# A change to a kernel

A Trainium2 kernel in raw Bass. Each change is traced through the code before it is run; then its result is given, and at the end why.

## The inputs

From the reference program:

~~~python
D_MODEL = 1024
BATCH = 1
SEQ = 1024
DEPTH = 1
MIX_WIDTH = D_MODEL
ATTN_HEADS = 8
HEAD_DIM = 64
ATTN_WIDTH = ATTN_HEADS * HEAD_DIM
CONV_WIDTH = MIX_WIDTH - ATTN_WIDTH
CONV_KERNEL = 31
IN_COLS = 3 * ATTN_WIDTH + 2 * CONV_WIDTH
Q_BLOCK = 128
PEER_HEADS = 8
PEER_KEY_DIM = 128
PEER_HALF = PEER_KEY_DIM // 2
N_KEYS = 128
N_EXPERTS = N_KEYS * N_KEYS
PEER_TOPK = 16
PEER_CHUNK = 128
EPS = 1e-6
kernel_name = "hymba_sbattn_conformer_peer"
_drawn_inputs = setup_inputs
def setup_inputs(seed: int = 0) -> dict:
    key = jax.random.key(seed)
    ks = jax.random.split(key, 16)
    f32 = jnp.float32
    n = lambda k, shape, s: (jax.random.normal(k, shape, f32) * s)
    gain = lambda k, shape: 1.0 + 0.01 * jax.random.normal(k, shape, f32)
    return {
        "x": jax.random.normal(ks[0], (BATCH, SEQ, D_MODEL), f32),
        "norm_mix_g": gain(ks[1], (DEPTH, D_MODEL)),
        "w_in": n(ks[2], (DEPTH, D_MODEL, IN_COLS), D_MODEL ** -0.5),
        "q_norm_g": gain(ks[3], (DEPTH, HEAD_DIM)),
        "k_norm_g": gain(ks[4], (DEPTH, HEAD_DIM)),
        "attn_out_g": gain(ks[5], (DEPTH, ATTN_WIDTH)),
        "conv_w": n(ks[6], (DEPTH, CONV_KERNEL, CONV_WIDTH), CONV_KERNEL ** -0.5),
        "conv_b": n(ks[7], (DEPTH, CONV_WIDTH), 0.01),
        "conv_ln_g": gain(ks[8], (DEPTH, CONV_WIDTH)),
        "conv_ln_b": n(ks[9], (DEPTH, CONV_WIDTH), 0.01),
        "w_out": n(ks[10], (DEPTH, MIX_WIDTH, D_MODEL), MIX_WIDTH ** -0.5),
        "norm_ffn_g": gain(ks[11], (DEPTH, D_MODEL)),
        "peer_wq": n(ks[12], (DEPTH, D_MODEL, PEER_HEADS * PEER_KEY_DIM), D_MODEL ** -0.5),
        "peer_k1": n(ks[13], (DEPTH, PEER_HEADS, N_KEYS, PEER_HALF), PEER_HALF ** -0.5),
        "peer_k2": n(ks[14], (DEPTH, PEER_HEADS, N_KEYS, PEER_HALF), PEER_HALF ** -0.5),
        "peer_u": n(jax.random.fold_in(ks[15], 0), (DEPTH, N_EXPERTS, D_MODEL), D_MODEL ** -0.5),
        "peer_v": n(jax.random.fold_in(ks[15], 1), (DEPTH, N_EXPERTS, D_MODEL), PEER_HEADS ** -0.5),
    }
def setup_inputs(seed=0):
    import zlib
    import numpy as np
    out = dict(_drawn_inputs(seed))
    spreads = {}
    factors = {'norm_mix_g': 3.718,
     'q_norm_g': 6.516,
     'k_norm_g': 7.229,
     'attn_out_g': 23.767,
     'conv_b': 13.901,
     'conv_ln_g': 33.823,
     'conv_ln_b': 34.447,
     'norm_ffn_g': 21.361}
    for name, (base, spread) in spreads.items():
        noise = np.random.default_rng([zlib.crc32(name.encode()), seed]).standard_normal(out[name].shape)
        drawn = base * np.exp(spread * noise) if base else spread * noise
        out[name] = __import__('jax').numpy.asarray(drawn.astype(out[name].dtype))
    for name, factor in factors.items():
        out[name] = (out[name] * factor).astype(out[name].dtype)
    return out
~~~

## The kernel

This version passes the check below. Parts that the changes do not touch are left out, as marked.

~~~python
import numpy as np
import concourse.bass as bass
from concourse import mybir
F32 = mybir.dt.float32
BF16 = mybir.dt.bfloat16
I32 = mybir.dt.int32
U32 = mybir.dt.uint32
ALU = mybir.AluOpType
ACT = mybir.ActivationFunctionType
AXX = mybir.AxisListType.X
P = 128
SEQ, D = 1024, 1024
CHUNKS = SEQ // P
KT_D = D // P
HEADS, HD = 8, 64
AW = HEADS * HD
CW = D - AW
AB = AW // P
CB = CW // P
TAPS = 31
HALO = TAPS - 1
COLS = 3 * AW + 2 * CW
BANK = 512
PH, TOPK, NKEYS = 8, 16, 128
HALF = 64
ROWS = PH * TOPK
EPS = 1e-6
# ... lines 28 to 34 stand in the diff
DIAGS = 8
SPREAD = TOPK + 1
# ... lines 37 to 43 left out
ATT_END = ATT0 + ATT_STEP * (HEADS - 1) + ATT_USE
UNITS = 2 * HEADS
# ... lines 46 to 49 left out
MIX, MIX_SLOTS = ATT_END + 6, 16
# ... lines 51 to 69 left out
def row_of(c, e):
    return ROWS * c + e
def hold(eng, sem, value, passed):
    eng.wait_ge(sem, value)
    eng.sem_inc(passed, 1)
# ... lines 75 to 85 left out
    def tile(self, name, shape, dt):
        size = int(np.prod(shape[1:])) * (2 if dt == BF16 else 4)
        t = self.nc.alloc_sbuf_tensor_at(name, list(shape), dt, offset=self.at)
        self.at += (size + 31) // 32 * 32
        return t
def build(nc, x, norm_mix_g, w_in, q_norm_g, k_norm_g, attn_out_g, conv_w, conv_b, conv_ln_g,
          conv_ln_b, w_out, norm_ffn_g, peer_wq, peer_k1, peer_k2, peer_u, peer_v, out):
    keep = Map(nc, nc.sbuf_base)
    ident = keep.tile("ident", [P, P], F32)
    ident_b = keep.tile("ident_b", [P, P], BF16)
    mask = keep.tile("mask", [P, P], BF16)
    kT = keep.tile("kT", [P, AB, SEQ], F32)
    vals = keep.tile("vals", [P, CHUNKS, AW], F32)
    keys_T = keep.tile("keys_T", [P, PH, NKEYS], F32)
    NVEC = KT_D + 4 * CB + 2
# ... lines 101 to 103 left out
    w_kept = keep.tile("w_kept", [P, KT_D, D], F32)
    actT = keep.tile("actT", [P, KT_D, P], F32)
    qT = keep.tile("qT", [P, AB, P], F32)
    conv_in = keep.tile("conv_in", [P, CB, HALO + P], F32)
    acc = keep.tile("acc", [P, CB, P], F32)
    h_res = keep.tile("h_res", [P, D], F32)
    g_ffn = keep.tile("g_ffn", [P, D], F32)
# ... lines 111 to 117 left out
    wo_sb = late.tile("wo_sb", [P, KT_D, D], F32)
# ... lines 119 to 130 left out
    g_q = vec[:, NVEC - 2:NVEC - 1]
    g_k = vec[:, NVEC - 1:NVEC]
    qT_spill = nc.dram_tensor("qT_spill", [CHUNKS, P, AW], F32, kind="Internal").ap()
    hT_spill = nc.dram_tensor("hT_spill", [P, CB, HALO + SEQ], F32, kind="Internal").ap()
    psum = nc.alloc_psum_tensor("psum", [P, 8, BANK], F32)
    S = Shared()
    S.ident = ident
    S.actT = actT
    S.keys_T = keys_T
    S.counting = counting
    S.h_res = h_res
    S.g_ffn = g_ffn
    S.hn_next = hn_next
    S.stat = stat
    S.gate_sum = gate_sum
    S.log_keep = log_keep
    S.relu_z = relu_z
    S.attT = actT
    S.experts = experts
    S.gates = gates
    S.dots = dots
    S.row_in = {kind: [nc.alloc_semaphore(f"{kind}_in{n}") for n in range(RING[kind])] for kind in "uv"}
    S.early_in = [nc.alloc_semaphore(f"early_in{n}") for n in range(EARLY_RING)]
    S.dotted = nc.alloc_semaphore("dotted")
    W = Scratch(log_keep[1][:, :].rearrange("p (h t) -> p h t", t=P), log_keep[0][:, 0:PH * CANDS],
                [r[:, :] for r in relu_z], top_v, top_i, best_v, best_i)
    S.q_in = nc.alloc_semaphore("q_in")
    S.c_in = nc.alloc_semaphore("c_in")
    S.wo_loaded = nc.alloc_semaphore("wo_loaded")
    S.tapped = nc.alloc_semaphore("tapped")
    S.conv_T = nc.alloc_semaphore("conv_T")
    S.bn_done = nc.alloc_semaphore("bn_done")
    S.ln_done = nc.alloc_semaphore("ln_done")
    S.ln_eps = nc.alloc_semaphore("ln_eps")
    S.ln_rooted = nc.alloc_semaphore("ln_rooted")
    S.ln_recip = nc.alloc_semaphore("ln_recip")
    S.cn_done = nc.alloc_semaphore("cn_done")
    S.cT_ready = nc.alloc_semaphore("cT_ready")
    S.swished = nc.alloc_semaphore("swished")
    S.z_ready = nc.alloc_semaphore("z_ready")
    S.abs_done = nc.alloc_semaphore("abs_done")
    S.exp_done = nc.alloc_semaphore("exp_done")
    S.ln_done1 = nc.alloc_semaphore("ln_done1")
    S.relu_done = nc.alloc_semaphore("relu_done")
    S.summed = nc.alloc_semaphore("summed")
    S.stick = nc.alloc_semaphore("stick")
    S.att_done = nc.alloc_semaphore("att_done")
    S.att_T = nc.alloc_semaphore("att_T")
    S.att_copied = nc.alloc_semaphore("att_copied")
    S.attended = nc.alloc_semaphore("attended")
    S.o_squared = nc.alloc_semaphore("o_squared")
    S.o_meaned = nc.alloc_semaphore("o_meaned")
    S.o_rooted = nc.alloc_semaphore("o_rooted")
    S.o_recip = nc.alloc_semaphore("o_recip")
    S.o_normed = nc.alloc_semaphore("o_normed")
    S.o_T = nc.alloc_semaphore("o_T")
    S.o_copied = nc.alloc_semaphore("o_copied")
    S.wq_loaded = nc.alloc_semaphore("wq_loaded")
    S.g_loaded = nc.alloc_semaphore("g_loaded")
    S.x_in = nc.alloc_semaphore("x_in")
    S.mixed = nc.alloc_semaphore("mixed")
    S.h_done = nc.alloc_semaphore("h_done")
    S.h_squared = nc.alloc_semaphore("h_squared")
    S.h_meaned = nc.alloc_semaphore("h_meaned")
    S.h_rooted = nc.alloc_semaphore("h_rooted")
    S.h_recip = nc.alloc_semaphore("h_recip")
    S.h_normed = nc.alloc_semaphore("h_normed")
    S.h_T = nc.alloc_semaphore("h_T")
    S.h_copied = nc.alloc_semaphore("h_copied")
    S.queried = nc.alloc_semaphore("queried")
    S.queries_copied = nc.alloc_semaphore("queries_copied")
    S.scored = nc.alloc_semaphore("scored")
    S.top8 = nc.alloc_semaphore("top8")
    S.index8 = nc.alloc_semaphore("index8")
    S.replaced = nc.alloc_semaphore("replaced")
    S.top16 = nc.alloc_semaphore("top16")
    S.index16 = nc.alloc_semaphore("index16")
    S.top_floated = nc.alloc_semaphore("top_floated")
    S.cand_done = nc.alloc_semaphore("cand_done")
    S.best8 = nc.alloc_semaphore("best8")
    S.bindex8 = nc.alloc_semaphore("bindex8")
    S.breplaced = nc.alloc_semaphore("breplaced")
    S.best16 = nc.alloc_semaphore("best16")
    S.bindex16 = nc.alloc_semaphore("bindex16")
    S.split = nc.alloc_semaphore("split")
    S.split_i = nc.alloc_semaphore("split_i")
    S.split_t = nc.alloc_semaphore("split_t")
    S.split_j = nc.alloc_semaphore("split_j")
    S.matched = nc.alloc_semaphore("matched")
    S.picked = nc.alloc_semaphore("picked")
    S.folded = nc.alloc_semaphore("folded")
    S.looked = nc.alloc_semaphore("looked")
    S.experts_done = nc.alloc_semaphore("experts_done")
    S.g_shifted = nc.alloc_semaphore("g_shifted")
    S.g_exped = nc.alloc_semaphore("g_exped")
    S.g_summed = nc.alloc_semaphore("g_summed")
    S.g_recip = nc.alloc_semaphore("g_recip")
    S.gates_done = nc.alloc_semaphore("gates_done")
    S.taken = nc.alloc_semaphore("taken")
    S.row_added = nc.alloc_semaphore("row_added")
    S.weighted = nc.alloc_semaphore("weighted")
    S.dve_passed = nc.alloc_semaphore("dve_passed")
# ... lines 233 to 240 left out
def phase0(block, nc, S, base, psum, ident, ident_b, mask, kT, vals, keys_T, w_kept, wo_sb, wq_sb, actT, qT,
           conv_in, acc, vec, counting, taps, g_mix, g_attn, b_conv, g_ln, b_ln, g_q, g_k, qT_spill,
           hT_spill, x, norm_mix_g, w_in, q_norm_g, k_norm_g, attn_out_g, conv_w, conv_b, conv_ln_g,
           conv_ln_b, w_out, norm_ffn_g, peer_wq, peer_k1, peer_k2, peer_u):
# ... lines 245 to 251 stand in the diff
    xnT = m.tile("xnT", [P, KT_D, P], F32)
    squares = m.tile("squares", [P, 2 * AW], F32)
    qn, kn = squares[:, 0:AW], squares[:, AW:]
    qT_out = m.tile("qT_out", [P, AW], F32)
# ... lines 256 to 266 stand in the diff
    relu_attT = S.h_res
    bn = m.tile("first_bn", [P, 6], F32)
    ln_stat = m.tile("first_ln_stat", [P, 8], F32)
    spare = vals[:, CHUNKS - 2:, :].rearrange("p c n -> p (c n)")
    wide = m.tile("first_wide", [P, SEQ], F32)[:, :]
    W = Scratch(spare.rearrange("p (h t) -> p h t", t=P), spare[:, 0:PH * CANDS], [wide, wide],
                taps_turn.tile("first_top_v", [P, PH, 2, TOPK], F32), taps_turn.tile("first_top_i", [P, PH, 2, TOPK], U32),
# ... lines 274 to 280 stand in the diff
    sem = nc.alloc_semaphore
    small_in, w_loaded = sem("small_in"), [sem(f"w_loaded{g}") for g in range(GROUPS)]
    x_loaded, consts, zeroed, setup_T, setup_copied = (
        sem("x_loaded"), sem("consts"), sem("zeroed"), sem("setup_T"), sem("setup_copied"))
    x_squared, x_meaned, x_rooted, x_recip, x_normed = (
        sem("x_squared"), sem("x_meaned"), sem("x_rooted"), sem("x_recip"), sem("x_normed"))
    xT_ready, xT_copied = sem("xT_ready"), sem("xT_copied")
    projected = [sem(f"projected{g}") for g in range(GROUPS)]
    qk_squared, qk_summed, qk_meaned, qk_rooted, qk_recip, q_normed, k_normed = (
        sem("qk_squared"), sem("qk_summed"), sem("qk_meaned"), sem("qk_rooted"), sem("qk_recip"),
        sem("q_normed"), sem("k_normed"))
    qT_ready, kT_ready, hT_ready = sem("qT_ready"), sem("kT_ready"), sem("hT_ready")
# ... lines 293 to 300 stand in the diff
    LAST = CHUNKS - 1
    o_norm, cn = soft[:, 0:AW], soft[:, AW:]
    hn = z_ps
    def block_of(a):
        n = a % 2 * (HEADS // 2) + a // 2
        return slice(n * P, (n + 1) * P)
    @block.sync
    def _(sp):
# ... lines 309 to 314 left out
        for v in (q_norm_g, k_norm_g):
            sp.dma_start(rows[r:r + 1, :].rearrange("o (two d) -> o two d", two=2),
# ... lines 317 to 331 stand in the diff
        def store_q(i):
            sp.wait_ge(qT_copied, i + 1)
            sp.dma_start(qT_spill[bass.ds(i, 1), :, :].rearrange("o p n -> (o p) n"),
                         qT_out[:, :]).then_inc(qT_stored, 16)
# ... lines 336 to 382 stand in the diff
    def _(pool):
        nc.gpsimd.memset(ident[:, :], 0.0).then_inc(zeroed, 1)
        nc.gpsimd.memset(mask[:, :], 0.0).then_inc(zeroed, 1)
        pool.wait_ge(zeroed, 2)
# ... lines 387 to 391 left out
                       allow_small_or_imprecise_dtypes=True).then_inc(consts, 1)
        pool.wait_ge(consts, 3)
# ... lines 394 to 400 stand in the diff
                pool.wait_ge(S.dotted, e - EARLY_RING + 1)
            nc.gpsimd.indirect_dma_start(
                w_kept[:, e % EARLY_RING, :], None, peer_u[0],
                bass.IndirectOffsetOnAxis(S.experts[0][:, e:e + 1], 0)).then_inc(S.early_in[e % EARLY_RING], 16)
    @block.tensor
    def _(pe):
# ... lines 407 to 413 left out
        def transpose_keys():
            pe.wait_ge(keys_in, 32)
            for h in range(PH):
                last = nc.tensor.transpose((X, Y)[h // 4][:, (h % 4) * P:(h % 4 + 1) * P],
                                           keys[:, h, :, :].rearrange("p a d -> p (a d)"), ident[:, :])
# ... lines 419 to 458 stand in the diff
            if not isinstance(i, int) or i:
                pe.wait_ge(hT_copied, i)
            pe.wait_ge(glu_done, i + 1)
            for c in range(CB):
# ... lines 463 to 473 stand in the diff
            last.then_inc(S.z_ready, UNITS)
        def first_transpose_weights():
            pe.wait_ge(S.att_done, UNITS)
# ... lines 477 to 479 left out
        def first_attend():
            pe.wait_ge(S.att_copied, 2 * HEADS)
            pe.wait_ge(hT_copied, 2)
            for a in range(HEADS):
                last = nc.tensor.matmul(tC[:, a * HD:(a + 1) * HD], relu_attT[:, block_of(a)],
                                        vals[:, 0, a * HD:(a + 1) * HD], start=True, stop=True)
# ... lines 486 to 496 stand in the diff
        def first_transpose_conv_back():
            pe.wait_ge(S.cn_done, 1)
            for c in range(CB):
# ... lines 500 to 508 stand in the diff
            score_keys(0, 0)
            score_keys(0, 1)
# ... lines 511 to 547 stand in the diff
            act.wait_ge(x_loaded, 16 * (i + 1))
            if not isinstance(i, int) or i:
                act.wait_ge(xT_ready, 2 * i)
                act.wait_ge(x_meaned, i)
            nc.scalar.activation(xn[:, :], x_in[:, :], ACT.Square, accum_out=x_stat[:, 0:1]).then_inc(x_squared, 1)
        def root_x(i):
            act.wait_ge(x_meaned, i + 1)
            if not isinstance(i, int) or i:
                act.wait_ge(x_recip, i)
            nc.scalar.activation(x_stat[:, 2:3], x_stat[:, 1:2], ACT.Sqrt).then_inc(x_rooted, 1)
        def copy_xT(i):
            act.wait_ge(setup_copied, 2)
            if i:
                act.wait_ge(projected[V], i)
            for k in range(KT_D):
                if k % 4 == 0:
# ... lines 564 to 574 stand in the diff
            if not isinstance(i, int) or i:
                act.wait_ge(glu_done, i)
            nc.scalar.activation(sig[:, :], ps[G], ACT.Sigmoid).then_inc(gated, 1)
        def root_qk(i):
            act.wait_ge(qk_meaned, 2 * (i + 1))
            if not isinstance(i, int) or i:
                act.wait_ge(qk_recip, i)
            nc.scalar.activation(qk_stat[:, 2, :], qk_stat[:, 1, :], ACT.Sqrt).then_inc(qk_rooted, 1)
        def copy_v(i):
            act.wait_ge(projected[V], i + 1)
            act.wait_ge(zeroed, 5)
            if i == CHUNKS - 2:
                act.wait_ge(S.experts_done, 1)
            nc.scalar.activation(vals[:, bass.ds(i, 1), :].rearrange("p o n -> p (o n)"), ps[V],
# ... lines 589 to 600 stand in the diff
            if not isinstance(i, int) or i:
# ... lines 602 to 607 stand in the diff
            nc.scalar.activation(relu_attT[:, :], z_ps, ACT.Relu).then_inc(S.relu_done, UNITS)
            act.wait_ge(S.abs_done, UNITS)
            nc.scalar.preload_act_table_set("natural_log_exp_and_others")
            nc.scalar.activation(soft[:, :], soft[:, :], ACT.Exp, scale=-1.0).then_inc(S.exp_done, UNITS)
            act.wait_ge(S.exp_done, UNITS)
            nc.scalar.activation(soft[:, :], soft[:, :], ACT.Ln, bias=1.0).then_inc(S.ln_done1, UNITS)
        def first_weigh():
            act.wait_ge(S.stick, UNITS)
            nc.scalar.activation(soft[:, :], soft[:, :], ACT.Exp).then_inc(S.att_done, UNITS)
        def first_copy_weights():
            act.wait_ge(S.att_T, 2 * HEADS)
            act.wait_ge(S.summed, UNITS)
            nc.scalar.activation(relu_attT[:, :], z_ps, ACT.Copy).then_inc(S.att_copied, 2 * HEADS)
        def first_rms():
            act.wait_ge(S.attended, HEADS)
            act.wait_ge(S.att_T, 2 * HEADS)
            nc.scalar.activation(o_norm, tC, ACT.Square, accum_out=S.stat[:, 0:1]).then_inc(S.o_squared, 1)
            act.wait_ge(S.o_meaned, 1)
            nc.scalar.activation(S.stat[:, 2:3], S.stat[:, 1:2], ACT.Sqrt).then_inc(S.o_rooted, 1)
        def first_copy_o():
            act.wait_ge(S.o_T, 1)
            for b in range(AB):
                nc.scalar.activation(actT[:, b, :], Y[:, b * P:(b + 1) * P], ACT.Copy,
                                     scale=g_attn[:, b:b + 1]).then_inc(S.o_copied, 1)
        def first_root_ln():
            act.wait_ge(S.ln_eps, 1)
            nc.scalar.activation(ln_stat[:, 3:4], ln_stat[:, 2:3], ACT.Sqrt).then_inc(S.ln_rooted, 1)
        def first_swish():
            act.wait_ge(S.cT_ready, 1)
            for c in range(CB):
# ... lines 638 to 677 stand in the diff
        def norm_x(i):
            dve.wait_ge(x_squared, i + 1)
            if not isinstance(i, int) or i:
# ... lines 681 to 688 left out
        def norm_qk(i):
# ... lines 690 to 701 left out
        def scale_qk(i):
# ... lines 703 to 714 left out
        def glu_(i):
            dve.wait_ge(gated, i + 1)
            dve.wait_ge(projected[A], i + 1)
            if not isinstance(i, int) or i:
                dve.wait_ge(hT_ready, i)
            nc.vector.tensor_tensor(glu[:, :], ps[A], sig[:, :], ALU.mult).then_inc(glu_done, 1)
        def first_accumulate():
# ... lines 722 to 727 left out
            dve.wait_ge(S.summed, UNITS)
            nc.vector.tensor_tensor(soft[:, :], z_ps, soft[:, :], ALU.subtract).then_inc(S.stick, UNITS)
        def first_norm_o():
            dve.wait_ge(S.o_squared, 1)
            nc.vector.tensor_scalar(S.stat[:, 1:2], S.stat[:, 0:1], 1.0 / AW, EPS, ALU.mult, ALU.add).then_inc(S.o_meaned, 1)
            dve.wait_ge(S.o_rooted, 1)
            nc.vector.reciprocal(S.stat[:, 3:4], S.stat[:, 2:3]).then_inc(S.o_recip, 1)
            dve.wait_ge(S.o_recip, 1)
# ... lines 736 to 744 stand in the diff
                if t == 0:
                    nc.vector.tensor_scalar(acc[:, c, :], conv_in[:, c, 0:P], taps[:, c, 0:1],
# ... lines 747 to 751 left out
        def convolve_first(f, lo, hi):
            for t in range(lo, hi):
                first_convolve(f, t)
        def first_ln():
# ... lines 756 to 771 left out
        def dot_early(lo, hi):
            for e in range(lo, hi):
# ... lines 774 to 777 left out
                nc.vector.tensor_tensor_reduce(out=row, in0=row, in1=hn, scale=1.0, scalar=0.0,
                                               op0=ALU.mult, op1=ALU.add,
                                               accum_out=S.dots[:, e:e + 1]).then_inc(S.dotted, 1)
        norm_x(0)
# ... lines 782 to 856 stand in the diff
            pe.wait_ge(S.stick, UNITS * (f + 1))
            pe.wait_ge(S.o_copied, AB * (f + 1))
            pe.wait_ge(S.swished, CB * (f + 1))
            pe.wait_ge(S.wo_loaded, 32 if later(f) else 16)
# ... lines 861 to 914 left out
    def copy_h(f):
        act.wait_ge(S.mixed, f + 1)
        for j in range(2):
            act.wait_ge(S.h_T, 2 * f + j + 1)
            nc.scalar.activation(S.actT[:, 4 * j:4 * j + 4, :],
                                 z[1][:, j * BANK:(j + 1) * BANK].rearrange("p (b t) -> p b t", t=P),
                                 ACT.Copy).then_inc(S.h_copied, 1)
    def copy_queries(f, part):
        act.wait_ge(S.queried, 2 * f + part + 1)
        nc.scalar.activation(W.queries[:, 4 * part:4 * part + 4, :],
                             z[0][:, part * BANK:(part + 1) * BANK].rearrange("p (h t) -> p h t", t=P),
                             ACT.Copy).then_inc(S.queries_copied, 1)
# ... lines 927 to 958 left out
        stage, part = n // 2, n % 2
# ... lines 960 to 985 left out
    parts = S.attT[:, 3, :].bitcast(BF16)
# ... lines 987 to 1004 left out
        stage, part = n // 2, n % 2
# ... lines 1006 to 1026 left out
    def shift_gates(f):
        dve.wait_ge(S.best16, PH * (f + 1))
        if f > 1:
            dve.wait_ge(S.weighted, PH * (f - 1))
        nc.vector.tensor_tensor(S.gates[f % 2][:, :].rearrange("p (h k) -> p h k", k=TOPK), W.best_v[:, :, :],
                                spread(W.best_v[:, 0, 0:1], [[TOPK, PH], [0, TOPK]]), ALU.subtract).then_inc(S.g_shifted, 1)
# ... lines 1033 to 1081 left out
        half, step = n // 4, n % 4
# ... lines 1083 to 1109 left out
def phase1(block, nc, S, W, base, psum, ident, ident_b, mask, kT, vals, keys_T, w_kept, wo_sb, wq_sb, actT, qT,
# ... lines 1111 to 1130 left out
    z_ps = psum[:, 4:6, :].rearrange("p b n -> p (b n)")
    t_ps, o_ps = psum[:, 6, :], psum[:, 7, :]
    w_ps = psum[:, 6:8, :].rearrange("p b n -> p (b n)")
    sem = nc.alloc_semaphore
    y_stored = sem("y_stored")
    TAP_OPS = TAPS * CB
    row_in, dotted = S.row_in, S.dotted
    gelued, diagonal, h_added, y_copied, half_added = (
        sem("gelued"), sem("diagonal"), sem("h_added"), sem("y_copied"), sem("half_added"))
    weighted, row_added = S.weighted, S.row_added
    pool_passed = sem("pool_passed")
    side_added = sem("side_added")
# ... lines 1143 to 1149 stand in the diff
    in_side = lambda c, e: row_of(c, e) in SIDE
    def pe_rows(n):
        return n + 1 - len([t for t in SIDE if t <= n])
# ... lines 1153 to 1157 left out
    def slot_before(kind, n):
        before = n - RING[kind]
# ... lines 1160 to 1180 left out
    def units_of(f):
        keys = (f + 1) * P
# ... lines 1183 to 1185 left out
    def z_of(f, a, u):
        lo, hi = bounds(f, u)
# ... lines 1188 to 1219 left out
    def _(pool):
# ... lines 1221 to 1230 left out
        def gather(kind, c, e):
            n = row_of(c, e)
# ... lines 1233 to 1238 stand in the diff
                hold(pool, side_added, SIDE.index(before) + 1, pool_passed)
            elif before >= 0:
                hold(pool, row_added, pe_rows(before), pool_passed)
            nc.gpsimd.indirect_dma_start(
                slot(kind, n), None, peer_u[0] if kind == "u" else peer_v[0],
                bass.IndirectOffsetOnAxis(S.experts[c % 2][:, e:e + 1], 0)).then_inc(landed(kind, n)[0], 16)
# ... lines 1245 to 1252 stand in the diff
    def _(pe):
        mix, transpose_h, query, score_keys = tensor_front(nc, pe, S, W, (z_ps, w_ps), wo_sb, wq_sb)
        def scores(f, a, u):
# ... lines 1256 to 1262 stand in the diff
            elif f >= 4:
                pe.wait_ge(S.stick, UNITS * f + 2 * (a - 1) + u + 1)
            else:
                pe.wait_ge(S.stick, UNITS * f + 2 * (a - 1))
            lo = HD * (a % 2)
# ... lines 1268 to 1274 left out
        def transpose_weights(f, a, u):
# ... lines 1276 to 1281 left out
            lo, hi = bounds(f, u)
# ... lines 1283 to 1362 left out
        def step(c, f):
            for s in range(SLOTS):
                if c is not None:
                    v = v_at(c, s)
                    if v is not None and not in_side(*v):
                        add_row(*v)
# ... lines 1369 to 1375 stand in the diff
                add_row(TAIL, e)
    @block.scalar
    def _(act):
        square_h, root_h, copy_h, copy_queries, exp_gates = scalar_front(nc, act, S, W, (z_ps, w_ps))
        def soften(f, a, u):
            lo, hi = bounds(f, u)
# ... lines 1382 to 1396 left out
        def weigh(f, a, u):
            lo, hi = bounds(f, u)
# ... lines 1399 to 1401 left out
        def copy_weights(f, a, u):
            lo, hi = bounds(f, u)
# ... lines 1404 to 1527 left out
    def _(dve):
        (add_residual, mean_h, norm_h, search_keys, add_candidates, search_candidates, shift_gates,
         split_positions, look_up, number_experts, finish_gates) = vector_front(nc, dve, S, W, (z_ps, w_ps), pe_rows)
        def accumulate(f, a, u):
            lo, hi = bounds(f, u)
# ... lines 1533 to 1548 left out
        def norm_o(f):
# ... lines 1550 to 1552 left out
            nc.vector.reciprocal(S.stat[:, 3:4], S.stat[:, 2:3]).then_inc(S.o_recip, 1)
            dve.wait_ge(S.o_recip, f + 1)
# ... lines 1555 to 1561 stand in the diff
                dve.wait_ge(S.tapped, TAP_OPS * f + t * CB)
            for c in range(CB):
                if t == 0:
                    nc.vector.tensor_scalar(acc[:, c, :], conv_in[:, c, 0:P], taps[:, c, 0:1],
# ... lines 1566 to 1598 left out
        def dot_row(c, e):
# ... lines 1600 to 1606 left out
            nc.vector.tensor_tensor_reduce(out=row, in0=row, in1=hn,
                                           scale=1.0, scalar=0.0, op0=ALU.mult, op1=ALU.add,
# ... lines 1609 to 1738 left out
~~~

## The check

Each version is built for the chip and then run in the instruction-level simulator with its race detector on. The run must end, and the outputs must be finite and agree with the reference within bounds. A version can fail by a data race, a semaphore race, a deadlock, NaN or inf, wrong values, a read of memory that it has not written, or a refusal by the build. The simulator fills memory that was never written with NaN and refuses most reads of bytes that still belong to an earlier tile.

## Change 1, to the kernel above

~~~diff
--- before.py
+++ after.py
@@ -28,7 +28,7 @@
 NEG = -1.0e30
 LOWEST = -3.0e38
 RING = {"u": 6, "v": 7}
-EARLY = 5 * TOPK
+EARLY = 7 * TOPK
 EARLY_RING = 8
 LAG = 20
 SLOTS = ROWS
@@ -245,7 +245,7 @@
     m = Map(nc, base)
     GROUPS = COLS // BANK
     Q, K, V, A, G = range(GROUPS)
-    ORDER = (Q, K, A, G, V)
+    ORDER = (A, G, Q, K, V)
     w_sb = m.tile("w_sb", [P, GROUPS, KT_D, BANK], F32)
     x_in = m.tile("x_in", [P, D], F32)
     xn = m.tile("xn", [P, D], F32)
@@ -256,11 +256,10 @@
     sig = m.tile("sig", [P, CW], F32)
     glu = m.tile("glu", [P, CW], F32)
     hT_out = m.tile("hT_out", [P, CB, P], F32)
-    before = m.tile("before", [P, CB, HALO], F32)
     rows = m.tile("rows", [P, P], F32)
     taps_turn = Map(nc, m.at)
     taps_row = m.tile("taps_row", [TAPS, CW], F32)
-    keys = S.h_res[:, :].rearrange("p (h a d) -> p h a d", h=PH, a=2)
+    keys = S.g_ffn[:, :].rearrange("p (h a d) -> p h a d", h=PH, a=2)
     x_stat = m.tile("x_stat", [P, 4], F32)
     qk_stat = m.tile("qk_stat", [P, 4, 2 * HEADS], F32)
     soft = S.hn_next
@@ -274,7 +273,7 @@
                 m.tile("first_best_v", [P, PH, TOPK], F32), m.tile("first_best_i", [P, PH, TOPK], U32))
     assert m.at <= nc.sbuf_usable_end
     NVEC = vec.shape[1]
-    ps = [psum[:, b, :] for b in (0, 1, 0, 4, 1)]
+    ps = [psum[:, b, :] for b in (0, 1, 4, 4, 1)]
     z_ps = psum[:, 2:4, :].rearrange("p b n -> p (b n)")
     X, Y = psum[:, 2, :], psum[:, 3, :]
     tA, tB, tC = psum[:, 5, :], psum[:, 6, :], psum[:, 7, :]
@@ -293,8 +292,8 @@
     qT_copied, kT_copied, hT_copied, v_copied = (
         sem("qT_copied"), sem("kT_copied"), sem("hT_copied"), sem("v_copied"))
     gated, glu_done = sem("gated"), sem("glu_done")
-    qT_stored, hT_stored, zeros_stored = sem("qT_stored"), sem("hT_stored"), sem("zeros_stored")
-    S.hT_copied, S.qT_stored, S.hT_stored = hT_copied, qT_stored, hT_stored
+    qT_stored, hT_stored, h_kept = sem("qT_stored"), sem("hT_stored"), sem("h_kept")
+    S.kT_copied, S.qT_stored, S.hT_stored = kT_copied, qT_stored, hT_stored
     w_second = sem("w_second")
     keys_in, keys_turned, keys_copied = sem("keys_in"), sem("keys_turned"), sem("keys_copied")
     NSMALL = 8
@@ -317,15 +316,13 @@
                          v[0:1, :].unsqueeze(1).to_broadcast([1, 2, HD])).then_inc(small_in, 16)
             r += 1
         sp.dma_start(taps_row[:, :], conv_w[0, :, :]).then_inc(small_in, 16)
-        for g in ORDER:
-            parts = 2 if g == Q else 1
+        def load_w(g):
+            parts = 2 if g == ORDER[0] else 1
             for n in range(parts):
                 k, rows_in = KT_D // parts, D // parts
                 sp.dma_start(w_sb[:, ORDER.index(g), n * k:(n + 1) * k, :],
                              w_in[0, n * rows_in:(n + 1) * rows_in, g * BANK:(g + 1) * BANK]
                              .rearrange("(k p) n -> p k n", p=P)).then_inc(w_second if n else w_loaded[g], 16)
-        for n, k in enumerate((peer_k1, peer_k2)):
-            sp.dma_start(keys[:, :, n, :], k[0].rearrange("h n d -> n h d")).then_inc(keys_in, 16)
         def next_x(i):
             sp.wait_ge(x_normed, i + 1)
             sp.dma_start(x_in[:, :], x[0, bass.ds((i + 1) * P, P), :]).then_inc(x_loaded, 16)
@@ -336,47 +333,41 @@
         def store_h(i):
             sp.wait_ge(hT_copied, i + 1)
             sp.dma_start(hT_spill[:, :, bass.ds(i * P + HALO, P)], hT_out[:, :, :]).then_inc(hT_stored, 16)
+        for g in (A, G, Q):
+            load_w(g)
         next_x(0)
-        sp.wait_ge(zeroed, 5)
-        sp.dma_start(hT_spill[:, :, 0:HALO], before[:, :, :]).then_inc(zeros_stored, 16)
+        for g in (K, V):
+            load_w(g)
+        for n, k in enumerate((peer_k1, peer_k2)):
+            sp.dma_start(keys[:, :, n, :], k[0].rearrange("h n d -> n h d")).then_inc(keys_in, 16)
+        store_h(0)
+        sp.dma_start(w_kept[:, :, :], w_out[0].rearrange("(k p) n -> p k n", p=P)).then_inc(S.wo_loaded, 16)
+        next_x(1)
         store_q(0)
-        store_h(0)
-        sp.wait_ge(qT_stored, 16)
-        sp.dma_start(qT[:, :, :].rearrange("p b t -> p (b t)"), qT_spill[0]).then_inc(S.q_in, 16)
-        sp.wait_ge(zeros_stored, 16)
-        sp.wait_ge(hT_stored, 16)
-        sp.dma_start(conv_in[:, :, :], hT_spill[:, :, 0:HALO + P]).then_inc(S.c_in, 16)
-        sp.dma_start(w_kept[:, :, :], w_out[0].rearrange("(k p) n -> p k n", p=P)).then_inc(S.wo_loaded, 16)
+        store_h(1)
+        next_x(2)
+        sp.wait_ge(keys_turned, 1)
         sp.dma_start(S.g_ffn[:, :], norm_ffn_g[0:1, :].to_broadcast([P, D])).then_inc(S.g_loaded, 16)
-        next_x(1)
-        store_q(1)
-        store_h(1)
-        sp.wait_ge(S.z_ready, UNITS)
-        sp.wait_ge(qT_stored, 32)
-        sp.dma_start(qT[:, :, :].rearrange("p b t -> p (b t)"), qT_spill[1]).then_inc(S.q_in, 16)
-        next_x(2)
         sp.wait_ge(S.attended, HEADS)
         sp.dma_start(S.h_res[:, :], x[0, 0:P, :]).then_inc(S.x_in, 16)
         sp.wait_ge(S.tapped, TAPS * CB)
         sp.wait_ge(hT_stored, 32)
         sp.dma_start(conv_in[:, :, :], hT_spill[:, :, P:2 * P + HALO]).then_inc(S.c_in, 16)
-        store_q(2)
-        store_h(2)
+        store_q(1)
+        sp.wait_ge(qT_stored, 32)
+        sp.dma_start(qT[:, :, :].rearrange("p b t -> p (b t)"), qT_spill[1]).then_inc(S.q_in, 16)
         sp.wait_ge(S.mixed, 1)
         sp.dma_start(w_kept[:, :, :], peer_wq[0].rearrange("(k p) n -> p k n", p=P)).then_inc(S.wq_loaded, 16)
-        next_x(3)
-        store_q(3)
-        store_h(3)
-        for i in range(4, LAST):
-            next_x(i)
+        for i in range(2, CHUNKS):
+            store_h(i)
+            if i < LAST - 1:
+                next_x(i + 1)
+            if i == LAST:
+                sp.wait_ge(projected[G], CHUNKS)
+                sp.dma_start(wo_sb[:, :, :], w_out[0].rearrange("(k p) n -> p k n", p=P)).then_inc(S.wo_loaded, 16)
             store_q(i)
-            store_h(i)
         sp.wait_ge(projected[K], CHUNKS)
-        sp.dma_start(wo_sb[:, :, :], w_out[0].rearrange("(k p) n -> p k n", p=P)).then_inc(S.wo_loaded, 16)
-        sp.wait_ge(projected[G], CHUNKS)
         sp.dma_start(wq_sb[:, :, :], peer_wq[0].rearrange("(k p) n -> p k n", p=P)).then_inc(S.wq_loaded, 16)
-        store_q(LAST)
-        store_h(LAST)
         sp.wait_ge(qT_stored, 16 * CHUNKS)
         sp.wait_ge(hT_stored, 16 * CHUNKS)
     @block.gpsimd
@@ -394,7 +385,7 @@
         nc.gpsimd.tensor_copy(ident_b[:, :], ident[:, :]).then_inc(consts, 1)
         nc.gpsimd.memset(kT[:, :, :], 0.0).then_inc(zeroed, 1)
         nc.gpsimd.memset(vals[:, :, :], 0.0).then_inc(zeroed, 1)
-        nc.gpsimd.memset(before[:, :, :], 0.0).then_inc(zeroed, 1)
+        nc.gpsimd.memset(conv_in[:, :, 0:HALO], 0.0).then_inc(zeroed, 1)
         pool.wait_ge(S.experts_done, 1)
         for e in range(EARLY):
             if e >= EARLY_RING:
@@ -419,40 +410,41 @@
             last.then_inc(keys_turned, 1)
         def transpose_x(i):
             pe.wait_ge(x_normed, i + 1)
-            if not isinstance(i, int) or i:
-                pe.wait_ge(qT_copied, i)
-                pe.wait_ge(kT_copied, i)
+            if i:
+                pe.wait_ge(xT_copied, KT_D * i)
             for k in range(KT_D):
                 last = nc.tensor.transpose((tA, tB)[k // 4][:, (k % 4) * P:(k % 4 + 1) * P],
                                            xn[:, k * P:(k + 1) * P], ident[:, :])
                 if k % 4 == 3:
                     last.then_inc(xT_ready, 1)
-        def project(i, g):
-            if isinstance(i, int) and i == 0:
+        def project(i, g, half=None):
+            if i == 0 and half != 1:
                 pe.wait_ge(w_loaded[g], 16)
-            if g == V:
-                pe.wait_ge(q_normed, i + 1)
-            elif g == G:
-                pe.wait_ge(k_normed, i + 1)
-            elif not isinstance(i, int) or i:
-                pe.wait_ge(*{Q: (v_copied, i), K: (gated, i), A: (glu_done, i)}[g])
-            for k in range(KT_D):
-                if isinstance(i, int) and i == 0 and g == Q and k == KT_D // 2:
+            if half != 1:
+                if g == V:
+                    pe.wait_ge(glu_done, i + 1)
+                elif g == K:
+                    pe.wait_ge(gated, i + 1)
+                elif i:
+                    pe.wait_ge(*{A: (v_copied, i), G: (kT_copied, i), Q: (qT_copied, i)}[g])
+            n = KT_D // 2
+            for k in {None: range(KT_D), 0: range(n), 1: range(n, KT_D)}[half]:
+                if i == 0 and g == ORDER[0] and k == n:
                     pe.wait_ge(w_second, 16)
-                if g == Q:
+                if g == ORDER[0]:
                     pe.wait_ge(xT_copied, KT_D * i + k + 1)
                 last = nc.tensor.matmul(ps[g], xnT[:, k, :], w_sb[:, ORDER.index(g), k, :],
                                         start=k == 0, stop=k == KT_D - 1)
-            last.then_inc(projected[g], 1)
+            if half != 0:
+                last.then_inc(projected[g], 1)
         def transpose_qk(i):
-            pe.wait_ge(xT_copied, KT_D * (i + 1))
             pe.wait_ge(q_normed, i + 1)
             for b in range(AB):
-                last = nc.tensor.transpose(tA[:, b * P:(b + 1) * P], qn[:, b * P:(b + 1) * P], ident[:, :])
+                last = nc.tensor.transpose(ps[Q][:, b * P:(b + 1) * P], qn[:, b * P:(b + 1) * P], ident[:, :])
             last.then_inc(qT_ready, 1)
             pe.wait_ge(k_normed, i + 1)
             for b in range(AB):
-                last = nc.tensor.transpose(tB[:, b * P:(b + 1) * P], kn[:, b * P:(b + 1) * P], ident[:, :])
+                last = nc.tensor.transpose(ps[K][:, b * P:(b + 1) * P], kn[:, b * P:(b + 1) * P], ident[:, :])
             last.then_inc(kT_ready, 1)
         def transpose_glu(i):
             pe.wait_ge(setup_copied, 2)
@@ -463,11 +455,11 @@
                 last = nc.tensor.transpose(tC[:, c * P:(c + 1) * P], glu[:, c * P:(c + 1) * P], ident[:, :])
             last.then_inc(hT_ready, 1)
         def first_scores():
-            pe.wait_ge(S.q_in, 16)
-            pe.wait_ge(keys_copied, 2)
+            pe.wait_ge(qT_copied, 1)
+            pe.wait_ge(kT_copied, 1)
             for a in range(HEADS):
                 lo = HD * (a % 2)
-                nc.tensor.matmul(z_ps[:, block_of(a)], qT[lo:lo + HD, a // 2, :],
+                nc.tensor.matmul(z_ps[:, block_of(a)], qT_out[lo:lo + HD, a // 2 * P:(a // 2 + 1) * P],
                                  kT[lo:lo + HD, a // 2, 0:P], start=True, stop=False)
                 last = nc.tensor.matmul(z_ps[:, block_of(a)], ident_b[:, :],
                                         mask[:, :], start=False, stop=True)
@@ -486,11 +478,13 @@
             last.then_inc(S.attended, HEADS)
         def first_transpose_conv():
             pe.wait_ge(S.tapped, TAPS * CB)
+            pe.wait_ge(keys_copied, 2)
             for c in range(CB):
                 last = nc.tensor.transpose(X[:, c * P:(c + 1) * P], acc[:, c, :], ident[:, :])
             last.then_inc(S.conv_T, 1)
         def first_transpose_o():
             pe.wait_ge(S.o_normed, 1)
+            pe.wait_ge(keys_copied, 2)
             for b in range(AB):
                 last = nc.tensor.transpose(Y[:, b * P:(b + 1) * P], o_norm[:, b * P:(b + 1) * P], ident[:, :])
             last.then_inc(S.o_T, 1)
@@ -500,9 +494,31 @@
                 last = nc.tensor.transpose(tC[:, c * P:(c + 1) * P], cn[:, c * P:(c + 1) * P], ident[:, :])
             last.then_inc(S.cT_ready, 1)
         mix, transpose_h, query, score_keys = tensor_front(nc, pe, S, W, (z_ps, z_ps), w_kept, w_kept)
-        def mix_first():
-            for n in range(MIX_SLOTS):
-                mix(0, n)
+        def chunk(i, after_g=None, after_q=None, after_k=None, inside_v=None):
+            project(i, A)
+            project(i, G)
+            if after_g:
+                after_g()
+            project(i, Q, 0)
+            transpose_glu(i)
+            project(i, Q, 1)
+            if after_q:
+                after_q()
+            project(i, K)
+            if after_k:
+                after_k()
+            if i < LAST:
+                transpose_x(i + 1)
+            project(i, V, 0)
+            if inside_v:
+                inside_v()
+            project(i, V, 1)
+        def attend_first():
+            first_attend()
+            transpose_keys()
+        def turn_back():
+            first_transpose_o()
+            first_transpose_conv()
         def query_first():
             for n in range(QUERY_SLOTS):
                 query(0, n)
@@ -511,37 +527,31 @@
         def score_first():
             score_keys(0, 2)
             score_keys(0, 3)
-        def chunk(i, between={}):
-            for g in ORDER:
-                project(i, g)
-                if g == G:
-                    transpose_qk(i)
-                if g in between:
-                    between[g]()
-            if i < LAST:
-                transpose_x(i + 1)
-            if i == 2:
-                pe.wait_ge(S.swished, CB)
-            transpose_glu(i)
         transpose_x(0)
-        chunk(0)
-        transpose_keys()
-        chunk(1, {Q: first_scores, G: first_transpose_weights})
-        chunk(2, {Q: first_attend, K: first_transpose_o, G: first_transpose_conv, V: first_transpose_conv_back})
-        project(3, Q)
-        mix_first()
-        project(3, K)
+        chunk(0, inside_v=lambda: transpose_qk(0))
+        first_scores()
+        chunk(1, after_g=first_transpose_weights, after_q=attend_first, after_k=turn_back,
+              inside_v=first_transpose_conv_back)
+        transpose_qk(1)
+        for n in range(MIX_SLOTS):
+            mix(0, n)
+        project(2, A)
         transpose_h(0)
-        project(3, A)
+        project(2, G, 0)
         query_first()
-        project(3, G)
+        project(2, G, 1)
+        project(2, Q, 0)
         score_first()
-        transpose_qk(3)
-        project(3, V)
-        transpose_x(4)
-        transpose_glu(3)
-        for i in range(4, CHUNKS):
+        pe.wait_ge(S.swished, CB)
+        transpose_glu(2)
+        project(2, Q, 1)
+        project(2, K)
+        transpose_x(3)
+        project(2, V)
+        transpose_qk(2)
+        for i in range(3, CHUNKS):
             chunk(i)
+            transpose_qk(i)
     @block.scalar
     def _(act):
         def square_x(i):
@@ -564,11 +574,12 @@
                     act.wait_ge(xT_ready, 2 * i + k // 4 + 1)
                 nc.scalar.activation(xnT[:, k, :], (tA, tB)[k // 4][:, (k % 4) * P:(k % 4 + 1) * P],
                                      ACT.Copy, scale=g_mix[:, k:k + 1]).then_inc(xT_copied, 1)
-        def square_qk(i):
-            if not isinstance(i, int) or i:
-                act.wait_ge(kT_ready, i)
-            for n, g in enumerate((Q, K)):
+        def square_qk(i, parts=(Q, K)):
+            for g in parts:
+                if i and g == Q:
+                    act.wait_ge(kT_ready, i)
                 act.wait_ge(projected[g], i + 1)
+                n = (Q, K).index(g)
                 nc.scalar.activation(squares[:, n * AW:(n + 1) * AW], ps[g], ACT.Square).then_inc(qk_squared, 1)
         def gate(i):
             act.wait_ge(projected[G], i + 1)
@@ -589,12 +600,14 @@
                                  ACT.Copy).then_inc(v_copied, 1)
         def copy_qk(i):
             act.wait_ge(qT_ready, i + 1)
-            if not isinstance(i, int) or i:
+            if i:
                 act.wait_ge(qT_stored, 16 * i)
-            nc.scalar.activation(qT_out[:, :], tA, ACT.Copy, scale=g_q).then_inc(qT_copied, 1)
+            if i == 1:
+                act.wait_ge(S.z_ready, UNITS)
+            nc.scalar.activation(qT_out[:, :], ps[Q], ACT.Copy, scale=g_q).then_inc(qT_copied, 1)
             act.wait_ge(kT_ready, i + 1)
             act.wait_ge(zeroed, 5)
-            nc.scalar.activation(kT[:, :, bass.ds(i * P, P)], tB.rearrange("p (b t) -> p b t", b=AB),
+            nc.scalar.activation(kT[:, :, bass.ds(i * P, P)], ps[K].rearrange("p (b t) -> p b t", b=AB),
                                  ACT.Copy, scale=g_k).then_inc(kT_copied, 1)
         def copy_glu(i):
             act.wait_ge(hT_ready, i + 1)
@@ -602,6 +615,10 @@
                 act.wait_ge(hT_stored, 16 * i)
             nc.scalar.activation(hT_out[:, :, :], tC.rearrange("p (b t) -> p b t", b=CB),
                                  ACT.Copy).then_inc(hT_copied, 1)
+            if i == 0:
+                act.wait_ge(zeroed, 5)
+                nc.scalar.activation(conv_in[:, :, HALO:HALO + P], tC.rearrange("p (b t) -> p b t", b=CB),
+                                     ACT.Copy).then_inc(h_kept, 1)
         def first_soften():
             act.wait_ge(S.z_ready, UNITS)
             nc.scalar.activation(soft[:, :], z_ps, ACT.Abs).then_inc(S.abs_done, UNITS)
@@ -638,40 +655,51 @@
                 nc.scalar.activation(actT[:, AB + c, :], tC[:, c * P:(c + 1) * P], ACT.Silu,
                                      bias=b_ln[:, c:c + 1], scale=g_ln[:, c:c + 1]).then_inc(S.swished, 1)
         square_h, root_h, copy_h, copy_queries, exp_gates = scalar_front(nc, act, S, W, (z_ps, z_ps))
-        def chunk(i, before_squares=(), before_gate=(), after_roots=(), after_v=()):
-            for piece in before_squares:
-                piece()
-            square_qk(i)
-            root_qk(i)
-            for piece in before_gate:
-                piece()
+        def chunk(i):
             gate(i)
-            copy_qk(i)
+            copy_glu(i)
             if i < LAST:
                 square_x(i + 1)
                 root_x(i + 1)
-            for piece in after_roots:
-                piece()
+            square_qk(i)
+            root_qk(i)
+            if i == 0:
+                copy_qk(0)
             copy_v(i)
-            for piece in after_v:
-                piece()
             if i < LAST:
                 copy_xT(i + 1)
-            copy_glu(i)
+            if i:
+                copy_qk(i)
         nc.scalar.preload_act_table(ACT.Sqrt)
         square_x(0)
         root_x(0)
         copy_xT(0)
         chunk(0)
-        chunk(1, before_squares=(first_soften,), before_gate=(first_weigh,), after_roots=(first_copy_weights,))
-        chunk(2, before_squares=(first_rms,), before_gate=(first_copy_o,), after_roots=(first_root_ln,),
-              after_v=(first_swish,))
+        first_soften()
+        first_weigh()
+        gate(1)
+        first_copy_weights()
+        copy_glu(1)
+        square_x(2)
+        root_x(2)
+        square_qk(1, (Q,))
+        first_rms()
+        square_qk(1, (K,))
+        first_copy_o()
+        first_root_ln()
+        root_qk(1)
+        first_swish()
+        copy_v(1)
+        copy_xT(2)
+        copy_qk(1)
         square_h(0)
         root_h(0)
-        chunk(3, before_gate=(lambda: copy_h(0), lambda: copy_queries(0, 0), lambda: copy_queries(0, 1)))
-        for i in range(4, CHUNKS):
+        copy_h(0)
+        copy_queries(0, 0)
+        copy_queries(0, 1)
+        for i in range(2, CHUNKS):
             chunk(i)
-            if i == 5:
+            if i == 4:
                 exp_gates(0)
     @block.vector
     def _(dve):
@@ -736,9 +764,11 @@
             nc.vector.tensor_scalar(o_norm, tC, S.stat[:, 3:4], None, ALU.mult).then_inc(S.o_normed, 1)
         def first_convolve(f, t):
             if t == 0:
-                dve.wait_ge(S.c_in, 16 * (f + 1))
                 if later(f):
+                    dve.wait_ge(S.c_in, 16 * f)
                     dve.wait_ge(S.conv_T, f)
+                else:
+                    dve.wait_ge(h_kept, 1)
             else:
                 dve.wait_ge(S.tapped, (TAPS * f + t) * CB)
             for c in range(CB):
@@ -782,75 +812,65 @@
         dve.wait_ge(setup_T, 1)
         nc.vector.tensor_copy(vec[:, :], tC[:, 0:NVEC]).then_inc(setup_copied, 1)
         nc.vector.tensor_copy(taps[:, :, :], tC[:, P:P + CB * 32].rearrange("p (c t) -> p c t", t=32)[:, :, 0:TAPS]).then_inc(setup_copied, 1)
+        glu_(0)
+        norm_x(1)
+        convolve_first(0, 0, 7)
         norm_qk(0)
         scale_qk(0)
-        glu_(0)
-        norm_x(1)
+        convolve_first(0, 7, 17)
+        first_accumulate()
+        convolve_first(0, 17, 21)
+        glu_(1)
+        norm_x(2)
+        convolve_first(0, 21, 26)
+        first_norm_o()
         dve.wait_ge(keys_turned, 1)
         for t, bank in enumerate((X, Y)):
             nc.vector.tensor_copy(keys_T[:, 4 * t:4 * t + 4, :],
                                   bank.rearrange("p (h n) -> p h n", n=NKEYS)).then_inc(keys_copied, 1)
-        dve.wait_ge(keys_copied, 2)
-        convolve_first(0, 0, 3)
+        convolve_first(0, 26, TAPS)
+        first_ln()
         norm_qk(1)
         scale_qk(1)
-        first_accumulate()
-        convolve_first(0, 3, 8)
-        glu_(1)
-        convolve_first(0, 8, 11)
-        norm_x(2)
-        convolve_first(0, 11, 20)
-        first_norm_o()
-        convolve_first(0, 20, 23)
-        norm_qk(2)
-        scale_qk(2)
-        convolve_first(0, 23, TAPS)
-        glu_(2)
-        norm_x(3)
-        first_ln()
-        convolve_first(1, 0, 12)
+        convolve_first(1, 0, 10)
         add_residual(0)
         mean_h(0)
         norm_h(0)
-        convolve_first(1, 12, 16)
-        norm_qk(3)
-        scale_qk(3)
-        convolve_first(1, 16, TAPS)
+        convolve_first(1, 10, 25)
         for stage in range(5):
             search_keys(0, 2 * stage)
+        glu_(2)
+        norm_x(3)
+        for stage in range(5):
+            search_keys(0, 2 * stage + 1)
+        norm_qk(2)
+        scale_qk(2)
+        for n in range(3):
+            add_candidates(0, n)
+        for n in range(10):
+            search_candidates(0, n)
+        shift_gates(0)
         glu_(3)
         norm_x(4)
-        for stage in range(5):
-            search_keys(0, 2 * stage + 1)
-        for n in range(3):
-            add_candidates(0, n)
-        for n in range(4):
-            search_candidates(0, n)
-        norm_qk(4)
-        scale_qk(4)
-        for n in range(4, 10):
-            search_candidates(0, n)
-        shift_gates(0)
         split_positions(0)
         for n in range(LOOKS):
             look_up(0, n)
         number_experts(0)
-        glu_(4)
-        norm_x(5)
         hn_go_live()
-        for i, lo in zip(range(5, CHUNKS), range(0, EARLY, 25)):
-            dot_early(lo, lo + 11)
+        norm_qk(3)
+        scale_qk(3)
+        convolve_first(1, 25, TAPS)
+        for i, lo in zip(range(4, CHUNKS), range(0, EARLY, 28)):
+            dot_early(lo, lo + 10)
+            glu_(i)
+            if i < LAST:
+                norm_x(i + 1)
+            dot_early(lo + 10, lo + 20)
             norm_qk(i)
             scale_qk(i)
-            dot_early(lo + 11, lo + 18)
-            glu_(i)
-            dot_early(lo + 18, lo + 21)
-            if i < LAST:
-                norm_x(i + 1)
-            dot_early(lo + 21, lo + 25)
-            if i == 6:
+            dot_early(lo + 20, lo + 28)
+            if i == 5:
                 finish_gates(0)
-        dot_early(3 * 25, EARLY)
 def tensor_front(nc, pe, S, W, z, wo_sb, wq_sb):
     def mix(f, n):
         if n == 0:
@@ -1143,7 +1163,7 @@
     FIRST, TAIL = 0, CHUNKS - 1
     CAUGHT = ROWS - LAG
     first_at = {4 + e * (SLOTS - 5) // CAUGHT: e for e in range(CAUGHT)}
-    SIDE = ([row_of(FIRST, e) for e in range(CAUGHT) if e % 3 == 2]
+    SIDE = ([row_of(FIRST, e) for e in range(CAUGHT) if e % 5 in (1, 3)]
             + [row_of(TAIL, e) for e in range(ROWS - LAG, ROWS) if e % 4 == 3])
     FIRST_SIDES = len([n for n in SIDE if n < ROWS])
     y_side = w_kept[:, KT_D - 2, :]
@@ -1233,6 +1253,8 @@
             before = slot_before(kind, n)
             if before >= 0 and kind == "u":
                 hold(pool, dotted, before + 1, pool_passed)
+            elif n == 0:
+                hold(pool, S.qT_stored, 16 * CHUNKS, pool_passed)
             elif n == RING["v"] - 1:
                 hold(pool, dotted, EARLY, pool_passed)
             elif before >= 0 and before in SIDE:
@@ -1245,8 +1267,6 @@
         def tail():
             for e in range(ROWS - LAG, ROWS):
                 gather("v", CHUNKS - 1, e)
-        pool.wait_ge(S.qT_stored, 16 * CHUNKS)
-        pool.wait_ge(S.hT_stored, 16 * CHUNKS)
         over_chunks(step)
         tail()
     @block.tensor
@@ -1256,7 +1276,7 @@
             lo_key, hi_key = bounds(f, u)
             z = z_of(f, a, u)
             if a == 0:
-                pe.wait_ge(S.q_in, 16 * (f + 1))
+                pe.wait_ge(S.q_in, 16 * f)
             if a < (1 if f >= 4 else 2):
                 pe.wait_ge(S.replaced, KEY_HALVES * f)
                 pe.wait_ge(S.index8, KEY_HALVES * f)
@@ -1369,7 +1389,7 @@
                     if s in ADD_H:
                         add_h(c, ADD_H.index(s))
                 front_slot(f, s)
-        pe.wait_ge(S.hT_copied, CHUNKS)
+        pe.wait_ge(S.kT_copied, CHUNKS)
         over_chunks(step)
         for e in range(ROWS - LAG, ROWS):
             if not in_side(TAIL, e):
@@ -1555,7 +1575,7 @@
             nc.vector.tensor_scalar(o_norm, o_ps, S.stat[:, 3:4], None, ALU.mult).then_inc(S.o_normed, 1)
         def convolve(f, t):
             if t == 0:
-                dve.wait_ge(S.c_in, 16 * (f + 1))
+                dve.wait_ge(S.c_in, 16 * f)
                 if later(f):
                     dve.wait_ge(S.conv_T, f)
             else:
~~~

### Trace

1. The hunks, in order.
- `EARLY` 80 to 112; `ORDER` becomes (A, G, Q, K, V), which moves the `w_sb` slots.
- Tile `before` removed; `keys` moves from `S.h_res` to `S.g_ffn`.
- `ps` banks: Q=0, K=1, V=4, A=4, G=1. `zeros_stored` becomes `h_kept`; `S.kT_copied` is shared.
- Sync queue reordered; chunk 0's `qT` and `conv_in` loads and the zero store into `hT_spill[:, :, 0:HALO]` are removed.
- GpSimd memsets `conv_in[:, :, 0:HALO]`.
- PE: new waits in `transpose_x` and `project`; q/k transposes go to banks 0 and 1; `first_scores` reads `qT_out`; new order.
- ScalarE: `copy_qk` reads `ps[Q]`, `ps[K]`; `copy_glu(0)` adds a second read of `tC` into `conv_in`; new order.
- VectorE: `first_convolve` waits, new order, `dot_early` ranges.
- Phase 1: `SIDE`, the wait on `qT_stored` moved into `gather`, `q_in` and `c_in` counts lowered by 16, PE's opening wait on `kT_copied`.

2. Projection banks. Bank 4: `project(i, V)` waits `glu_done >= i+1`, the reader of `ps[A]`; `project(i+1, A)` waits `v_copied >= i+1`. Bank 1: `project(i, K)` waits `gated >= i+1`; `project(i, G)` waits `kT_copied >= i`. Bank 0: `project(i, Q)` waits `qT_copied >= i`. `transpose_qk` overwrites banks 0 and 1 after `q_normed` and `k_normed`; the body of `scale_qk` is left out. The split groups in banks 0, 1 and 4 have only writes to banks 2, 3 and 7 between their halves, so no `start=True` clears their bits. `transpose_x(i)` waits `xT_copied >= 8*i`, covering the reads of `tA` and `tB`. These close.

3. Bank 7 (`tC`), chunk 0. `transpose_glu(0)` writes it and raises `hT_ready` to 1. `copy_glu(0)` now reads it twice: first `hT_out ... .then_inc(hT_copied, 1)`, then, after `act.wait_ge(zeroed, 5)`, `conv_in[:, :, HALO:HALO + P] ... .then_inc(h_kept, 1)`. The next writer is `transpose_glu(1)`, whose direct waits are `setup_copied >= 2`, `hT_copied >= 1` and `glu_done >= 2`. `hT_copied` belongs to the first read only. Does anything order the second read before that write?

4. Following the chains into PE. `glu_done >= 2` comes from `glu_(1)`. On VectorE it follows `convolve_first(0, 0, 7)`, whose `t == 0` trip executes `dve.wait_ge(h_kept, 1)`. That wait stands ahead of `glu_(1)` in VectorE's stream, so `h_kept`, VectorE's wait, `glu_done` and PE's wait form a chain. The second read is complete before `transpose_glu(1)`.

5. Bank 7, chunk 1. `first_attend` writes `tC` after `hT_copied >= 2`; ScalarE runs `first_copy_weights` and then `copy_glu(1)`, which needs `hT_ready >= 2`, raised before `attend_first`, and `hT_stored >= 16` from `store_h(0)`. `first_transpose_conv_back` overwrites `tC` after `cn_done`, from `first_ln`, which follows `first_norm_o`. On PE it also follows `first_transpose_o`, which waits `o_normed`. `transpose_glu(2)` has `pe.wait_ge(S.swished, CB)` before it. No gap.

6. Banks 2 and 3 (`z_ps`, X, Y). `transpose_keys` now writes X and Y straight after `first_attend`, which waits `att_copied >= 16`, the last printed read of `z_ps`. Both transposes in `turn_back` wait `keys_copied >= 2`. `mix(0)` waits `o_copied` and `swished`, and `swished` descends from `cn_done`, after `first_ln` read X. Ordered.

7. `keys` in `g_ffn`. The DMA writes 8·2·64 = 1024 columns, matching `[P, D]`. The gain load waits `keys_turned >= 1`. `relu_attT` (`h_res`) no longer has the keys ahead of it. Its overwrite by `x` waits `S.attended`.

8. `qT_out`. `first_scores` reads it after `qT_copied >= 1` and `kT_copied >= 1`; the slice for a=7 is partitions 64:128, columns 384:512, in range. `copy_qk(1)` waits `z_ready >= UNITS` and `qT_stored >= 16`. `qT` is first written from `qT_spill[1]`, giving `q_in` = 16 = 16·f at f=1. Whether phase 1's later loads hold absolute `q_in` or `c_in` counts is in lines left out.

9. `conv_in` and `hT_spill`. The memset is the fifth `zeroed` increment, and it reaches VectorE through `h_kept`. The reload for f=1 waits `tapped >= 124` and `hT_stored >= 32`, and reads columns 128:286. Chunk 0 stored 30:158 and chunk 1 stored 158:286, so columns 0:30 are not read by any printed line. `c_in` = 16 matches `16 * f`.

10. Deadlock, sync queue against the engines.
- `next_x(0)` needs only `norm_x(0)`. `store_h(0)` needs A, G and the first half of Q, all loaded earlier.
- `next_x(1)` needs `norm_x(1)`, after `square_x(1)`. `store_q(0)` follows `copy_qk(0)`, which needs `transpose_qk(0)` inside V; ScalarE reaches it before `copy_v(0)`. `transpose_x(1)` precedes it on PE and needs `xT_copied >= 8`, already given.
- `next_x(2)` needs `norm_x(2)`, which comes before `first_norm_o`. `keys_turned` and `attended` follow.
- `project(1, K)` precedes `turn_back`; ScalarE's `first_rms` needs `first_norm_o`, which is independent of K.
- `first_root_ln` needs `conv_T`, from `turn_back`, which needs all taps and `keys_copied`; VectorE supplies both first.
- `mix(0)` follows `transpose_qk(1)`, needing `scale_qk(1)`, needing `root_qk(1)`, before `first_swish`; `project(1, V, 1)` follows `cn_done`. No cycle.
- `copy_qk(1)` precedes `square_h(0)`. `project(2, G, 0)` needs `kT_copied >= 2`; `query_first` needs `wq_loaded`, after `store_q(1)` and `mixed`.
- `gate(2)` follows `copy_queries(0, 1)`; `score_first` depends on `search_keys`, whose waits are left out.

11. Loop tail. `next_x` runs for 0, 1, 2, then i+1 = 3..6, so `x_loaded` reaches 128. At i=2 the queue does `store_h(2)`, then `next_x(3)`, waiting `x_normed >= 4`, from `norm_x(3)`. That needs `square_x(3)`, which needs x chunk 3, loaded by `next_x(2)`. Consistent. `store_q(2)` then follows; `copy_qk(3)` needs it later.

12. `xn` reuse. `square_x(i)` waits `xT_ready >= 2*i`; `copy_xT(i)` waits `projected[V] >= i`, and V is still last. `squares`: `square_qk(1, (Q,))` waits `kT_ready >= 1`, which also precedes the K half.

13. Weight overlays. `wo_sb` loads after `projected[G] >= 8`, so it must overlay slots 0 and 1 (A, G); `wq_sb` after K covers slots 2 and 3. Each slot pair is 32 KiB, one `[P, 8, 1024]` fp32 tile, so the new `ORDER` matches. The base offsets are left out.

14. Early rows. `lo` = 0, 28, 56, 84 covers 0..111 = `EARLY`; 112 exceeds `CAUGHT` = 108 and stays below 128. How `EARLY` enters phase 1's slot schedule is left out. `copy_v(6)` waits `experts_done`, guarding `spare`, which `number_experts(0)` gives early.

15. Phase 1's gathers. The wait on `hT_stored >= 128` is gone. `qT_stored >= 128` now holds only n == 0, which should be the first v row. It implies `copy_qk(7)`'s q copy completed; `copy_glu(7)` waited only for `hT_stored >= 112`. `store_h(7)` is issued before `store_q(7)` on one queue, and the Trainium skill, "DMA: Bandwidth & Descriptors", states that completion is not FIFO per issuing engine. A ring slot overlaying `hT_out` might race with that store. `hT_out` lies 80 KiB + 4 + 4 + 4 + 4 + 2 + 2 + 2 = 102 KiB past `base`; the ring's offsets are left out, so the overlap cannot be established. The u gathers issued ahead of v row 0 lose both waits and rest on `slot_before`, also left out.

16. Weighing. Every printed PSUM and SBUF reuse closes, the counts agree, and no cycle appears. The riskiest new printed access is the second read of `tC`, closed by `dve.wait_ge(h_kept, 1)`. The open possibility is a race in step 15, resting on unseen layout. On the printed lines the forecast is a pass, with a data race the likeliest alternative.

Verdict before the run: it passes the check (chance of passing: 57 in 100).

### Result

The version failed with a data race.

~~~text
RaceCondition: Single-core race (core 0)
WRITE(ring_v_2858) without proper synchronization with prior op READ(squares_88) which is PE instruction #638, but this WRITE is only synchronized with PE instructions through #637. The current op is SDMA packets on SWDGE queue 0 (qPoolDynamic) engines 0,1,2,3,4,5,6,7,8,9,10,11,12,13,14,15 (#118 on engine 0).
Prior Instruction I-1473 :  PE Matmult wait:S[k_normed]>=8 out=[dt.float32@psum_set+512:[[4096, 128], [1, 128]]] in=[dt.float32@ident_49_set:[[128, 128], [1, 128]], dt.float32@squares_88_set+512:[[1024, 128], [1, 128]]] start_tensor_calc=True stop_tensor_calc=True is_transpose=True tile_size=(128, 128) tile_position=(0, 0) 
Current Instruction I-2955 :  PL DMACopy out=[dt.float32@ring_v_2858_set+2048:[[6144, 128], [1, 1024]]] in=[dt.float32@in_peer_v_set:[[1024, 16384], [1, 1024]], dt.int32@experts0_68_set+2:[[128, 128], [1, 1]], R[Pool_last_index_2953]] queue=qPoolDynamic mode=Copy oob_is_err=True cce_op=AluOpType.bypass single_packet=False ant_dge_precooked=False  update:S[v_in2]+=16
~~~

## Trying a fix

The gather of v row 2 (`experts0` +2, `v_in2`) writes `ring_v` over bytes that PE #638 reads: the transpose of `kn` (`squares` +512) after `k_normed` >= 8. Pool is ordered only through #637, the last q transpose. The moved hold on `S.qT_stored` reaches `qT_copied` and `qT_ready`, never the k transposes. Dropping the `S.hT_stored` wait set this off: `transpose_glu` formerly followed `transpose_qk`, but now precedes it, so restoring that wait alone would not suffice. `kT_copied` >= `CHUNKS` covers the k reads. The ring lies over `hT_out` too: `kn` occupies 94 to 96 KiB past `base`, `hT_out` 102 to 104, and six 4 KiB slots with slot 2 over `kn` also cover it, so `store_h(7)` gets its own wait as a precaution. Both belong before v row 0's hold, leaving u gathers unheld.

~~~diff
--- before.py
+++ after.py
@@ -1255,4 +1255,6 @@
                 hold(pool, dotted, before + 1, pool_passed)
             elif n == 0:
+                pool.wait_ge(S.kT_copied, CHUNKS)
+                pool.wait_ge(S.hT_stored, 16 * CHUNKS)
                 hold(pool, S.qT_stored, 16 * CHUNKS, pool_passed)
             elif n == RING["v"] - 1:
~~~

`kT_copied` reaches 8 only after every k transpose, and `hT_stored` reaches 128 only after `store_h(7)` has read `hT_out`, so every v gather follows both. Neither producer depends on a v gather, and plain waits leave `pool_passed` unchanged. The u gathers issued ahead of v row 0 still rest on `dotted`; later ones inherit the waits. A fault in left-out phase 1 lines could still show, which keeps the chance below certainty. Chance of passing: 80 in 100.

The patched version passed the check.

The pass confirms that the two waits together close the reported race; neither was run alone, and the patched version was not run on a chip. The message names only `kn`; that the ring covers `hT_out` rests on the layout arithmetic. It is a cure, at the price of holding v row 0 until the last k copy and `store_h(7)`. "never the k transposes" is true of chunk 7's only; earlier chunks' are covered. "Dropping the `S.hT_stored` wait set this off" names only half: with `transpose_qk(7)` now after `transpose_glu(7)`, the race would have been there with that wait kept. That v row 0 is the first v gather, and where the u ring lies, rest on lines left out.

## Why change 1 failed

The deciding rule comes from the Trainium skill, "Trainium Architecture — The Big Picture": engines synchronize only through semaphores, so a wait covers only what precedes its increment. Before the change, Pool's opening `pool.wait_ge(S.hT_stored, 16 * CHUNKS)` covered chunk 7's k transposes, because `transpose_glu(7)` came after `transpose_qk(7)` on PE, and it covered `store_h(7)`'s read of `hT_out`.

A chip is exposed too: a gather landing early would corrupt chunk 7 of `kT`.

The trace in hindsight. Step 15 reached the place but stopped short. It noted that `qT_stored >= 128` "implies `copy_qk(7)`'s q copy completed", then examined `hT_out` as the tile at risk in phase 0's tail, and did not ask what else the removed `hT_stored` wait implied on PE. It was right to suspect an overlay on `hT_out`: the message's slot places that tile inside the ring as well.

The printed code showed more. The loop `chunk(i)`, `transpose_qk(i)` makes the k transposes last, and PE's phase 1 wait moved from `S.hT_copied` to `S.kT_copied` while GpSimd got no matching wait. The ring's offsets are left out, but a hold on `qT_stored` signals an overlay near `qT_out`, and `squares` is allocated directly before it. Step 12 checked `squares` against phase 0 writers only. Step 16 then discounted an unclosed race and forecast a pass. The patched version gives GpSimd the missing wait on `kT_copied`, and one on `hT_stored` besides.

Step 2 is also false in one clause: it allows only writes to banks 2, 3 and 7 between the halves, but `transpose_qk(0)` writes banks 0 and 1 between V's halves. Its conclusion holds, since V is in bank 4.

To carry over. When a change reorders the tail of a phase, or drops or narrows a wait at the handover of reused memory, find the last accesses to it on each engine and every DMA that may still be in flight on it, and check that whatever writes the reused space is ordered after them, directly or through a chain of waits.
